# A change to a kernel

A Trainium2 kernel in Tile for eight cores. Each change is traced through the code before it is run; then its result is given, and at the end why.

## The inputs

From the reference program:

~~~python
D_MODEL = 1024
BATCH = 1
SEQ = 512
DEPTH = 2
N_MIXERS = 2
N_RET = (DEPTH + 1) // 2
N_FOX = DEPTH // 2
D_PLE = 256
D_FF = 2816
EPS = 1e-6
RET_DK = 256
RET_HEADS = D_MODEL // RET_DK
RET_DV = 2 * RET_DK
RET_CHUNK = 128
ROPE_BASE = 10000.0
RET_IN = RET_HEADS * (2 * RET_DK + 2 * RET_DV)
FOX_DH = 64
FOX_HEADS = D_MODEL // FOX_DH
FOX_BLOCK = 128
FOX_IN = 3 * FOX_HEADS * FOX_DH + FOX_HEADS
kernel_name = "hybrid_retention_forgetting_attention_macaron"
_drawn_inputs = setup_float32
def setup_float32(seed: int = 0) -> dict:
    key = jax.random.key(0)
    ks = jax.random.split(key, 14)
    f32 = jnp.float32
    nrm = lambda k, shape, fan: jax.random.normal(k, shape, f32) * (fan ** -0.5)
    return {
        "x": jax.random.normal(ks[0], (BATCH, SEQ, D_MODEL), f32),
        "p": jax.random.normal(ks[1], (DEPTH, BATCH, SEQ, D_PLE), f32),
        "norm_w": 1.0 + 0.02 * jax.random.normal(ks[2], (DEPTH, 4, D_MODEL), f32),
        "ffn_w_in": nrm(ks[3], (DEPTH, 2, D_MODEL, 2 * D_FF), D_MODEL),
        "ffn_w_out": nrm(ks[4], (DEPTH, 2, D_FF, D_MODEL), D_FF),
        "ret_w_in": nrm(ks[5], (N_RET, D_MODEL, RET_IN), D_MODEL),
        "ret_gn_w": 1.0 + 0.02 * jax.random.normal(ks[6], (N_RET, RET_HEADS, RET_DV), f32),
        "ret_w_out": nrm(ks[7], (N_RET, RET_HEADS * RET_DV, D_MODEL), RET_HEADS * RET_DV),
        "fox_w_in": nrm(ks[8], (N_FOX, D_MODEL, FOX_IN), D_MODEL),
        "fox_b_f": jax.random.uniform(ks[9], (N_FOX, FOX_HEADS), f32, 1.0, 4.0),
        "fox_w_out": nrm(ks[10], (N_FOX, D_MODEL, D_MODEL), D_MODEL),
        "ple_w_proj": nrm(ks[11], (DEPTH, D_PLE, D_MODEL), D_PLE),
        "ple_w_gate": nrm(ks[12], (DEPTH, D_MODEL, D_MODEL), D_MODEL),
        "final_norm_w": 1.0 + 0.02 * jax.random.normal(ks[13], (D_MODEL,), f32),
    }
def setup_float32(seed=0):
    import zlib
    import numpy as np
    out = dict(_drawn_inputs(seed))
    spreads = {}
    factors = {}
    for name, (base, spread) in spreads.items():
        noise = np.random.default_rng([zlib.crc32(name.encode()), seed]).standard_normal(out[name].shape)
        drawn = base * np.exp(spread * noise) if base else spread * noise
        out[name] = __import__('jax').numpy.asarray(drawn.astype(out[name].dtype))
    for name, factor in factors.items():
        out[name] = (out[name] * factor).astype(out[name].dtype)
    return out
def setup_inputs():
    return {k: jnp.asarray(v).astype(jnp.bfloat16) for k, v in setup_float32(0).items()}
~~~

## The kernel

This version passes the check below. Parts that the changes do not touch are left out, as marked.

~~~python
import numpy as np
import ml_dtypes
import concourse.bass as bass
from concourse import mybir
F32 = mybir.dt.float32
BF = mybir.dt.bfloat16
I32 = mybir.dt.int32
AF = mybir.ActivationFunctionType
# ... lines 9 to 15 stand in the diff
MAGIC = 0x5F3759DF
ALL = ("core_a", "core_b", "hbm")
def input_shard_spec():
    return {
        "ffn_w_out": (None, None, ALL, None),
        "ret_gn_w": (None, ("core_a", "core_b"), "hbm"),
        "ret_w_out": (None, ALL, None),
        "fox_b_f": (None, ALL),
        "fox_w_out": (None, ALL, None),
    }
def _tables():
    t = {}
    half = 128
    inv = (10000.0 ** (-np.arange(half, dtype=np.float32) / np.float32(half))).astype(np.float32)
# ... lines 30 to 34 left out
    dec = np.where(x[None] >= 0, np.exp(lg[:, None, None] * np.maximum(x, 0)[None]), 0.0) / 16.0
    t["dec"] = np.repeat(dec, 2, axis=0).astype(np.float32)
    sel = np.zeros((8, 128, 8), np.float32)
    for c in range(8):
        sel[c, :, (c // 2) * 2:(c // 2) * 2 + 2] = 1.0
    t["sel"] = sel
    t["ident"] = np.eye(128, dtype=np.float32)
    t["tri"] = (np.arange(128)[:, None] <= np.arange(128)[None, :]).astype(np.float32)
    t["nmask"] = np.where(np.arange(128)[None, :] <= np.arange(128)[:, None], 0.0, -1e30).astype(np.float32)
    ep = np.zeros((128, 128), np.float32)
    rem = np.float32(EPS)
    for i in range(3):
        pc = rem.astype(ml_dtypes.bfloat16).astype(np.float32)
        ep[i] = pc
        rem = np.float32(rem - pc)
# ... lines 50 to 55 left out
def kernel(tc, ins, outs):
# ... lines 57 to 60 left out
    dr = {
        "cos": nc.inline_tensor(tb["cos"], name="t_cos"),
        "sin": nc.inline_tensor(tb["sin"], name="t_sin"),
        "dec": nc.inline_tensor(tb["dec"], name="t_dec"),
        "sel": nc.inline_tensor(tb["sel"], name="t_sel"),
        "identf": nc.inline_tensor(tb["ident"], name="t_identf"),
        "identb": nc.inline_tensor(tb["ident"].astype(bf16), name="t_identb"),
        "tri": nc.inline_tensor(tb["tri"], name="t_tri"),
        "nmask": nc.inline_tensor(tb["nmask"].astype(bf16), name="t_nmask"),
        "eps": nc.inline_tensor(tb["eps"].astype(bf16), name="t_eps"),
        "sel6": nc.inline_tensor(tb["sel6"].astype(bf16), name="t_sel6"),
    }
    import contextlib
    es = contextlib.ExitStack()
    with es:
# ... lines 76 to 93 stand in the diff
        W = {}
        MB = 1 << 20
        queue = []
        key = [None]
        def ld(out, in_, nbytes):
            queue.append((out, in_, nbytes, key[0]))
        def need(k):
            last = max((i for i, q in enumerate(queue) if q[3] == k), default=-1)
            for _ in range(last + 1):
                o, i, n, _k = queue.pop(0)
                S.dma_start(out=o, in_=i)
        def pump(budget=None, after=None):
            while queue and (budget is None or budget > 0):
                o, i, n, _k = queue.pop(0)
                ins_ = S.dma_start(out=o, in_=i)
                if after is not None:
                    tc.add_manual_dep(ins_.ins, after.ins.name, mybir.DependencyInfo(
# ... lines 111 to 117 stand in the diff
            kk = 8 // split
            for i in range(split):
                for h in range(2):
                    ld(wi[:, h, kk * i:kk * i + kk, :],
                       src[:, kk * i:kk * i + kk, bass.ds(pid * 352 + 2816 * h, 352)], 0.69 * MB / split)
            wo = wt([128, 3, 1024], BF, "wo", 2)
            ld(wo[:, 0:2, :], ins["ffn_w_out"][l, j, 0:256, :].rearrange("(k p) d -> p k d", p=128), 0.5 * MB)
# ... lines 125 to 136 stand in the diff
        sel = wt([128, 8], F32, "sel")
        identf = wt([128, 128], F32, "identf")
        epsb = wt([128, 128], BF, "epsb")
        tri = wt([128, 128], F32, "tri")
        nmask = wt([128, 128], BF, "nmask")
        sel6 = wt([6, 2, 128], BF, "sel6")
        ld(epsb[:], dr["eps"][:], 0)
        key[0] = "ret"
        wr = wt([128, 8, 4, 256], BF, "big", 3)
        rs = ins["ret_w_in"][0].rearrange("(k p) f -> p k f", p=128)
        hd = pid // 2
        for k2 in range(2):
            ks = slice(4 * k2, 4 * k2 + 4)
            ld(wr[:, ks, 0, :], rs[:, ks, bass.ds(hd * 256, 256)], 0.25 * MB)
            ld(wr[:, ks, 1, :], rs[:, ks, bass.ds(hd * 256 + 1024, 256)], 0.25 * MB)
            ld(wr[:, ks, 2, :], rs[:, ks, bass.ds(pid * 256 + 2048, 256)], 0.25 * MB)
            ld(wr[:, ks, 3, :], rs[:, ks, bass.ds(pid * 256 + 4096, 256)], 0.25 * MB)
        ld(cos[:], dr["cos"][:], 0.25 * MB)
        ld(sin[:], dr["sin"][:], 0.25 * MB)
        ld(dec[:], dr["dec"][bass.ds(pid, 1)].rearrange("o p f -> (o p) f"), 0.25 * MB)
        ld(sel[:], dr["sel"][bass.ds(pid, 1)].rearrange("o p f -> (o p) f"), 0)
        ld(identf[:], dr["identf"][:], 0.06 * MB)
        gnw = wt([128, 2], BF, "gnw")
        for i in range(2):
            ld(gnw[:, i:i + 1], ins["ret_gn_w"][0, 0, 128 * i:128 * i + 128].rearrange("(p o) -> p o", o=1), 0)
        wro = wt([128, 2, 1024], BF, "wro")
        ld(wro[:], ins["ret_w_out"][0].rearrange("(k p) d -> p k d", p=128), 0.5 * MB)
        pump()
        load_ffn(0, 1)
        def load_ple(l):
# ... lines 167 to 175 stand in the diff
                ld(wg[:, 2 * i:2 * i + 2, :], src[:, 2 * i:2 * i + 2, :], 0.5 * MB)
            W["wg", l] = wg
            W["wpj", l] = wpj
            W["po", l] = po
        load_ple(0)
        wf = wt([128, 8, 386], BF, "wf")
        wfo = wt([128, 1024], BF, "wfo")
        bfc = wt([128, 2], BF, "bfc")
        def load_fox():
            key[0] = "fox"
            fs = ins["fox_w_in"][0].rearrange("(k p) f -> p k f", p=128)
            for i in range(3):
                ld(wf[:, :, 128 * i:128 * i + 128], fs[:, :, bass.ds(pid * 128 + 1024 * i, 128)], 0.4 * MB)
            ld(wf[:, :, 384:386], fs[:, :, bass.ds(pid * 2 + 3072, 2)], 0.1 * MB)
            ld(wfo[:], ins["fox_w_out"][0], 0.25 * MB)
            ld(bfc[:], ins["fox_b_f"][0:1, :].to_broadcast([128, 2]), 0)
            ld(tri[:], dr["tri"][:], 0.06 * MB)
            ld(nmask[:], dr["nmask"][:], 0.03 * MB)
            ld(sel6[:], dr["sel6"][:], 0)
        onesb = wt([128, 128], BF, "onesb")
        V.memset(onesb[:], 1.0)
        onesk = wt([128, 128], BF, "onesk")
        V.memset(onesk[:], 1.0 / 1024)
        onesf = wt([128, 128], F32, "onesf")
        V.memset(onesf[:], 1.0)
        def psA():
            return pp.tile([128, 512], F32, name="psA", bufs=4)
        def psO():
# ... lines 204 to 209 stand in the diff
            V.tensor_scalar(y[:].bitcast(I32), x.bitcast(I32), -0.5, float(MAGIC), op0=OP.mult, op1=OP.add)
            for it in range(iters):
                V.tensor_tensor(a[:], y[:], y[:], op=OP.mult)
                V.scalar_tensor_tensor(a[:], a[:], -0.5, x, op0=OP.mult, op1=OP.mult)
                V.scalar_tensor_tensor(out_ap if it == iters - 1 else y[:], a[:], 1.5, y[:], op0=OP.add, op1=OP.mult)
        nwT = wt([128, 9, 8], F32, "nwT")
# ... lines 216 to 253 stand in the diff
            def mv(self, k):
                return self.t[:, k, :]
        class XG:
            def __init__(self, t):
# ... lines 258 to 285 stand in the diff
            V.tensor_tensor(xn[:], hw[:], r[:].unsqueeze(1).to_broadcast([128, 8, TL]), op=OP.mult)
# ... lines 287 to 345 stand in the diff
                for gu in range(2):
                    for k in range(8):
                        P.matmul(pg[0:mm, gu * T:gu * T + T], wi[:, gu, k, 128 * m:128 * m + mm], X_.mv(k),
                                 start=(k == 0), stop=(k == 7))
# ... lines 350 to 357 stand in the diff
                kts.append((lambda dt, m=m, mm=mm: wo[0:mm, m, 128 * dt:128 * dt + 128], hid[0:mm, m, :]))
            yield from out_proj(s, kts, 0.25)
        kT = wt([128, 2, 512], BF, "kT")
        vR = wt([128, 4, 256], BF, "vR")
        gnh = wt([128, 2], F32, "gnh")
        def ret(s):
# ... lines 364 to 373 stand in the diff
                    for k in range(8):
                        P.matmul(p1[:, hf * T:hf * T + T], wr[:, k, i, 128 * hf:128 * hf + 128], X_.mv(k),
# ... lines 376 to 460 stand in the diff
        lf = wt([128, 4, 2], F32, "lf")
        pcs = wt([6, 512], BF, "pcs")
        def fox(s):
# ... lines 464 to 471 stand in the diff
                for k in range(8):
                    P.matmul(pq[:, i * T:i * T + T], wf[:, k, 128 * i:128 * i + 128], X_.mv(k),
# ... lines 474 to 620 stand in the diff
            done.add((s, name))
            if all((q, name) in done for q in range(NS)):
                if name == "ffn00":
                    load_ffn(1, 0)
                    load_fox()
                elif name == "ret":
                    ple_proj(0)
                    load_ple(1)
                elif name == "ffn01":
                    load_ffn(1, 1)
# ... lines 631 to 641 stand in the diff
                yield from norm_ag(s, l * 4 + 1)
                yield from (ret if l == 0 else fox)(s)
                mark(s, "ret" if l == 0 else "fox")
                yield from norm_ag(s, l * 4 + 2)
                yield from ffn(s, l, 1)
                mark(s, f"ffn{l}1")
                yield from ple(s, l)
                mark(s, f"ple{l}")
                if l == 0:
                    yield from norm_ag(s, 4)
                else:
                    yield from final(s)
        gens = [stream(s) for s in range(NS)]
        ready = [0.0] * NS
        urgent = [False] * NS
        t, last = 0.0, 0
        live = set(range(NS))
# ... lines 659 to 669 left out
~~~

## The check

Each version is built for the chip and then run in the instruction-level simulator with its race detector on. The run must end, and the outputs must be finite and agree with the reference within bounds. A version can fail by a data race, a semaphore race, a deadlock, NaN or inf, wrong values, a read of memory that it has not written, or a refusal by the build. The simulator fills memory that was never written with NaN and refuses most reads of bytes that still belong to an earlier tile. Tile gives a tile its slot at its first write; tiles of one tag take their slots in the order in which the code first writes them, while other ready work may be reordered; a deadlock over slots is found when the kernel is built. The race detector takes semaphore waits and drains, with what follows from them, as order. Queue order serves between TensorE's matmuls and transposes, except in the row-tile case below; on another engine it does not order a compute instruction's write after an earlier compute instruction's read, whatever the distance. It also counts as data races, when nothing orders them, two engines on one PSUM bank and 32-partition quadrant, reads included; two matmuls from different row tiles of one tiling mode into one bank and quadrant; and two Pool instructions in which different Q7 cores both read or both write the same 16 partitions, the cores being counted from each operand's start partition. A wait on an engine's compute instruction covers its earlier compute instructions. Most reads of SBUF or PSUM bytes last written under another tensor's name are refused, padding included.

## Change 1, to the kernel above

~~~diff
--- before.py
+++ after.py
@@ -9,7 +9,7 @@
 OP = mybir.AluOpType
 AX = mybir.AxisListType
 G = [list(range(8))]
-NS = 2
+NS = 4
 T = 512 // NS
 TL = T // 8
 EPS = 1e-6
@@ -76,18 +76,21 @@
         wp = es.enter_context(tc.sbuf_pool(name="wp", bufs=1))
         ap = es.enter_context(tc.sbuf_pool(name="ap", bufs=2))
         pp = es.enter_context(tc.psum_pool(name="pp", bufs=1))
-        pid = nc.sync.partition_id()
         V, A, P, S = nc.vector, nc.scalar, nc.tensor, nc.sync
         ET = mybir.EngineType
         es.enter_context(tc.manual_schedule(engines={ET.PE, ET.Activation, ET.DVE, ET.Pool, ET.SP}))
         def wt(shape, dt, name, bufs=1):
             return wp.tile(shape, dt, name=name, bufs=bufs)
         xt = wt([128, 4, 1024], BF, "big", 3)
-        xo = ap.tile([TL, NS, 1024], BF, name="xg0", bufs=1)
-        nw = ap.tile([9, 1024], BF, name="rota")
+        xo = wt([NS * TL, 1024], BF, "xo")
+        nw = wt([9, 1024], BF, "nw")
         identb = wt([128, 128], BF, "identb")
-        for t in range(2):
-            A.dma_start(out=xt[:, t, :], in_=ins["x"][0, 128 * t:128 * t + 128, :])
+        for t in range(1):
+            S.dma_start(out=xt[:, t, :], in_=ins["x"][0, 128 * t:128 * t + 128, :])
+        pid = nc.sync.partition_id()
+        warm = wt([128, 1], F32, "warm")
+        V.memset(warm[:], 0.0)
+        A.activation(warm[:], warm[:], AF.Tanh)
         A.dma_start(out=identb[:], in_=dr["identb"][:])
         A.dma_start(out=nw[0:8, :], in_=ins["norm_w"].rearrange("l n d -> (l n) d"))
         A.dma_start(out=nw[8:9, :], in_=ins["final_norm_w"].rearrange("(o d) -> o d", o=1))
@@ -111,7 +114,7 @@
                         mybir.DependencyClass.Sync, mybir.DependencyReason.DATA), reason="load pacing")
                 if budget is not None:
                     budget -= n
-        def load_ffn(l, j, split=1):
+        def load_ffn(l, j, split=2):
             key[0] = ("ffn", l, j)
             wi = wt([128, 2, 8, 352], BF, "wi", 2)
             src = ins["ffn_w_in"][l, j].rearrange("(k p) f -> p k f", p=128)
@@ -125,12 +128,15 @@
             ld(wo[0:96, 2, :], ins["ffn_w_out"][l, j, 256:352, :], 0.19 * MB)
             W["wi", l, j] = wi
             W["wo", l, j] = wo
-        load_ffn(0, 0, split=2)
+        load_ffn(0, 0)
+        for t in range(1, 4):
+            queue.insert(3 + t, (xt[:, t, :], ins["x"][0, 128 * t:128 * t + 128, :], 0, None))
+        def own(dst, src):
+            S_ = src.rearrange("(s c i) d -> s c i d", s=NS, i=TL)
+            for s in range(NS):
+                ld(dst[s * TL:s * TL + TL, :], S_[s, bass.ds(pid, 1)].rearrange("o i d -> (o i) d"), 0)
+        own(xo, ins["x"][0])
         pump()
-        for t in range(2, 4):
-            ld(xt[:, t, :], ins["x"][0, 128 * t:128 * t + 128, :], 0)
-        for s in range(NS):
-            ld(xo[:, s, :], ins["x"][0, bass.ds(pid * TL + s * T, TL), :], 0)
         cos = wt([128, 512], F32, "cos")
         sin = wt([128, 512], F32, "sin")
         dec = wt([128, 512], F32, "dec")
@@ -167,9 +173,8 @@
             key[0] = ("ple", l)
             wpj = wt([128, 2, 1024], BF, "wpj")
             ld(wpj[:], ins["ple_w_proj"][l].rearrange("(k p) d -> p k d", p=128), 0.5 * MB)
-            po = wt([TL, NS, 256], BF, "po")
-            for s in range(NS):
-                ld(po[:, s, :], ins["p"][l, 0, bass.ds(pid * TL + s * T, TL), :], 0)
+            po = wt([NS * TL, 256], BF, "po")
+            own(po, ins["p"][l, 0])
             wg = wt([128, 8, 1024], BF, "big", 3)
             src = ins["ple_w_gate"][l].rearrange("(k p) d -> p k d", p=128)
             for i in range(4):
@@ -204,6 +209,8 @@
             return pp.tile([128, 512], F32, name="psO", bufs=2)
         def psS():
             return pp.tile([128, 512], F32, name="psS", bufs=2)
+        def tick(inst):
+            pump(1, inst)
         def newton(out_ap, x, shape, tag, iters=2):
             y = ap.tile(shape, F32, name=f"ny{tag}")
             a = ap.tile(shape, F32, name=f"na{tag}")
@@ -216,38 +223,37 @@
         H = [wt([128, 8, TL], F32, f"h{s}") for s in range(NS)]
         ss0 = wt([128, 4], F32, "ss0")
         rst0 = wt([128, 4], F32, "rst0")
-        x0T = [ap.tile([128, 8, T], BF, name="xc") for s in range(NS)]
+        x0T = [ap.tile([128, 8, T], BF, name="xc", bufs=4) for s in range(NS)]
         def start_x(s):
-            nt = T // 128
-            for t in range(nt * s, nt * s + nt):
-                sqj = ap.tile([128, 1024], BF, name="rotb")
-                A.activation(sqj[:], xt[:, t, :], AF.Square, accum_out=ss0[:, t:t + 1])
+            sqj = ap.tile([128, 1024], BF, name="xa")
+            A.activation(sqj[:], xt[:, s, :], AF.Square, accum_out=ss0[:, s:s + 1])
             if s == 0:
                 pt = pp.tile([128, 8, 10], BF, name="psS", bufs=2)
                 for k in range(8):
                     P.transpose(pt[:, k, 0:9], nw[:, 128 * k:128 * k + 128], identb[0:9, 0:9])
                 V.tensor_copy(nwT[:], pt[:, :, 0:9].rearrange("p k n -> p n k"))
-            sl = slice(nt * s, nt * s + nt)
-            x = ap.tile([128, nt], F32, name="nx0")
+            sl = slice(s, s + 1)
+            x = ap.tile([128, 1], F32, name="nx0")
             V.tensor_scalar(x[:], ss0[:, sl], 1.0 / 1024, EPS, op0=OP.mult, op1=OP.add)
-            newton(rst0[:, sl], x[:], [128, nt], "t")
-            for t in range(nt * s, nt * s + nt):
-                xn = ap.tile([128, 1024], BF, name="rotb")
-                V.tensor_scalar(xn[:], xt[:, t, :], rst0[:, t:t + 1], None, op0=OP.mult)
-                px = pp.tile([128, 8, 128], BF, name="psA", bufs=4)
-                for k in range(8):
-                    P.transpose(px[:, k, :], xn[:, 128 * k:128 * k + 128], identb[:])
-                tt = t - nt * s
-                V.tensor_tensor(x0T[s][:, 0:4, 128 * tt:128 * tt + 128], px[:, 0:4, :],
-                                nwT[:, 0, 0:4].unsqueeze(2).to_broadcast([128, 4, 128]), op=OP.mult)
-                for k in range(4, 8):
-                    A.activation(x0T[s][:, k, 128 * tt:128 * tt + 128], px[:, k, :], AF.Copy,
-                                 scale=nwT[:, 0, k:k + 1])
-        def start_h(s):
-            ph = pp.tile([128, 8, TL], BF, name="psS", bufs=2)
+            newton(rst0[:, sl], x[:], [128, 1], "t")
+            xn = ap.tile([128, 1024], BF, name="xa")
+            V.tensor_scalar(xn[:], xt[:, s, :], rst0[:, sl], None, op0=OP.mult)
+            if s > 0:
+                yield 0.0, 3.0, True
+            px = pp.tile([128, 8, 128], BF, name="psA", bufs=4)
             for k in range(8):
-                P.transpose(ph[:, k, :], xo[:, s, 128 * k:128 * k + 128], identb[0:TL, 0:TL])
-            V.tensor_copy(H[s][:], ph[:])
+                P.transpose(px[:, k, :], xn[:, 128 * k:128 * k + 128], identb[:])
+            V.tensor_tensor(x0T[s][:, 0:4, :], px[:, 0:4, :],
+                            nwT[:, 0, 0:4].unsqueeze(2).to_broadcast([128, 4, 128]), op=OP.mult)
+            for k in range(4, 8):
+                A.activation(x0T[s][:, k, :], px[:, k, :], AF.Copy, scale=nwT[:, 0, k:k + 1])
+            yield 0.6, 0.8, False
+        def start_h():
+            ph = pp.tile([128, 8, NS * TL], BF, name="psS", bufs=2)
+            for k in range(8):
+                P.transpose(ph[:, k, :], xo[:, 128 * k:128 * k + 128], identb[0:NS * TL, 0:NS * TL])
+            for s in range(NS):
+                V.tensor_copy(H[s][:], ph[:, :, s * TL:s * TL + TL])
         class X0:
             def __init__(self, s):
                 self.t = x0T[s]
@@ -258,28 +264,23 @@
                 self.t = t
             def mv(self, k):
                 return self.t[:, :, k, :]
-            def flat(self, s):
-                c = ap.tile([128, 8, T], BF, name="xc")
-                V.tensor_copy(c[:].rearrange("p k (r t) -> p k r t", t=TL), self.t[:].rearrange("p r k t -> p k r t"))
+            def flat(self):
+                c = ap.tile([128, 8, T], BF, name="xc", bufs=4)
+                A.copy(c[:].rearrange("p k (r t) -> p k r t", t=TL), self.t[:].rearrange("p r k t -> p k r t"))
                 self.c = c
-            def st(self, k, t):
-                return self.c[:, k, 128 * t:128 * t + 128]
+            def st(self, k):
+                return self.c[:, k, :]
         X = [X0(s) for s in range(NS)]
-        SQ = {}
-        def norm_a(s, idx):
+        def norm(s, idx):
             h = H[s]
-            if s not in SQ:
-                sq = ap.tile([128, 2, 4 * TL], BF, name=f"sq{s}")
-                A.activation(sq[:].rearrange("p b f -> p (b f)"), h[:].rearrange("p k t -> p (k t)"), AF.Square)
-                SQ[s] = sq
+            sq = ap.tile([128, 8, TL], BF, name=f"sq{s}")
+            A.activation(sq[:], h[:], AF.Square)
             hw = ap.tile([128, 8, TL], F32, name=f"hw{s}")
             V.tensor_tensor(hw[:], h[:], nwT[:, idx, :].unsqueeze(2).to_broadcast([128, 8, TL]), op=OP.mult)
-            return SQ.pop(s), hw
-        def norm_b(s, sq, hw):
             ps = psS()
             P.matmul(ps[:, 0:TL], epsb[:], onesb[:, 0:TL], start=True, stop=False)
             for k in range(8):
-                P.matmul(ps[:, 0:TL], onesk[:], sq[:, k // 4, (k % 4) * TL:(k % 4 + 1) * TL], start=False, stop=(k == 7))
+                P.matmul(ps[:, 0:TL], onesk[:], sq[:, k, :], start=False, stop=(k == 7))
             r = ap.tile([128, TL], F32, name=f"rstd{s}")
             newton(r[:], ps[:, 0:TL], [128, TL], f"s{s}")
             xn = ap.tile([128, 8, TL], BF, name=f"xn{s}")
@@ -287,59 +288,48 @@
             return xn
         def norm_ag(s, idx):
             xg = ap.tile([128, 8, 8, TL], BF, name=f"xg{s}", bufs=1)
-            with tc.collective(replica_groups=G, shared_outs=[xg[:]], sems=1, stream=f"s{s}0") as cc:
-                sq, hw = norm_a(s, idx)
-                xn = norm_b(s, sq, hw)
+            with tc.collective(replica_groups=G, shared_outs=[xg[:]], sems=1, stream=f"s{s}") as cc:
+                xn = norm(s, idx)
                 (r,) = cc.sems
                 inc = cc.remote_dma_broadcast_einops(
                     xg[:].rearrange("p r k t -> p r (k t)"), xn[:].rearrange("p k t -> p (k t)"),
                     remote_sem=r, repeat="R p f -> S p R f")
                 cc.wait_inc(r, inc, acquire=[xg[:]])
             X[s] = XG(xg)
-            yield 0.3, 6.0, False
+            yield 0.3, 5.0, False
         def out_proj(s, kts, scale):
             nk = len(kts)
-            red = ap.tile([128, 2, 4, TL], BF, name=f"red{s}")
-            sq = ap.tile([128, 2, 4 * TL], BF, name=f"sq{s}")
-            for b in range(2):
-                part = ap.tile([128, 8, 4, TL], BF, name=f"part{s}{b}", bufs=1)
-                pss = [psO(), psO()]
-                for j0, j1 in ((0, max(1, nk - 1)), (max(1, nk - 1), nk)):
-                    for q in range(2):
-                        for i in range(2):
-                            for j in range(j0, j1):
-                                w, m = kts[j]
-                                P.matmul(pss[q][:, i * T:i * T + T], w(4 * b + 2 * q + i), m,
-                                         start=(j == 0 and i == 0), stop=(j == nk - 1), skip_group_check=True)
+            red = ap.tile([128, 8, TL], BF, name=f"red{s}")
+            part = ap.tile([128, 8, 8, TL], BF, name=f"part{s}", bufs=1)
+            pss = [psO(), psO()]
+            for j0, j1 in ((0, max(1, nk - 1)), (max(1, nk - 1), nk)):
                 for q in range(2):
-                    dst = part[:, :, 2 * q:2 * q + 2, :].rearrange("p r k t -> p k r t")
-                    src = pss[q][:].rearrange("p (k r t) -> p k r t", k=2, t=TL)
-                    if q == 0:
-                        A.activation(dst, src, AF.Copy, scale=scale)
-                    else:
-                        V.tensor_scalar(dst, src, scale, None, op0=OP.mult)
-                with tc.collective(replica_groups=G, shared_outs=[red[:, b]], shared_ins=[part[:]], sems=1,
-                                   stream=f"s{s}{b}") as cc:
-                    (r,) = cc.sems
-                    inc = cc.remote_dma_broadcast_einops(
-                        red[:, b].rearrange("p k t -> p (k t)"), part[:].rearrange("p r k t -> p r (k t)"),
-                        remote_sem=r, reduce="R p S f -> S p f", op=OP.add)
-                    cc.wait_inc(r, inc, acquire=[red[:, b]], acquire_for_writing=[part[:]])
-                if b == 0:
-                    yield 4 * nk * 0.131, 0.0, False
+                    for i in range(4):
+                        for j in range(j0, j1):
+                            w, m = kts[j]
+                            P.matmul(pss[q][:, i * T:i * T + T], w(4 * q + i), m,
+                                     start=(j == 0 and i == 0), stop=(j == nk - 1), skip_group_check=True)
+            for q in range(2):
+                dst = part[:, :, 4 * q:4 * q + 4, :].rearrange("p r k t -> p k r t")
+                sv = pss[q][:].rearrange("p (k r t) -> p k r t", k=4, t=TL)
+                if q == 0:
+                    A.activation(dst, sv, AF.Copy, scale=scale)
                 else:
-                    yield 4 * nk * 0.131, 4.2, True
-            for b in range(2):
-                hb = H[s][:, 4 * b:4 * b + 4, :]
-                add = V.tensor_tensor(hb, hb, red[:, b], op=OP.add)
-                A.activation(sq[:, b], hb, AF.Square)
-            pump(1.0 * MB, add)
-            SQ[s] = sq
+                    ev = V.tensor_scalar(dst, sv, scale, None, op0=OP.mult)
+            with tc.collective(replica_groups=G, shared_outs=[red[:]], shared_ins=[part[:]], sems=1, stream=f"s{s}") as cc:
+                (r,) = cc.sems
+                inc = cc.remote_dma_broadcast_einops(
+                    red[:].rearrange("p k t -> p (k t)"), part[:].rearrange("p r k t -> p r (k t)"),
+                    remote_sem=r, reduce="R p S f -> S p f", op=OP.add)
+                cc.wait_inc(r, inc, acquire=[red[:]], acquire_for_writing=[part[:]])
+            tick(ev)
+            yield 8 * nk * 0.066, 4.8, True
+            V.tensor_tensor(H[s][:], H[s][:], red[:], op=OP.add)
         def ffn(s, l, j):
             X_ = X[s]
             need(("ffn", l, j))
             wi, wo = W["wi", l, j], W["wo", l, j]
-            hid = ap.tile([128, 3, T], BF, name=f"hid{s}")
+            hid = ap.tile([128, 3, T], BF, name="hid")
             for m in range(3):
                 mm = 128 if m < 2 else 96
                 pg = psA()
@@ -350,8 +340,10 @@
                 th = ap.tile([128, T], F32, name="th")
                 A.activation(th[0:mm, :], pg[0:mm, 0:T], AF.Tanh, scale=0.5)
                 V.scalar_tensor_tensor(th[0:mm, :], th[0:mm, :], 1.0, pg[0:mm, 0:T], op0=OP.add, op1=OP.mult)
-                V.tensor_tensor(hid[0:mm, m, :], th[0:mm, :], pg[0:mm, T:2 * T], op=OP.mult)
-                yield 2.1, 0.0, False
+                ev = V.tensor_tensor(hid[0:mm, m, :], th[0:mm, :], pg[0:mm, T:2 * T], op=OP.mult)
+                if m == 0:
+                    tick(ev)
+                yield 1.05, 0.0, False
             kts = []
             for m in range(3):
                 mm = 128 if m < 2 else 96
@@ -364,10 +356,10 @@
             need("ret")
             X_ = X[s]
             c0 = s * T
-            nt = T // 128
             qT = ap.tile([128, 2, T], BF, name="qT")
             if s == 0:
                 V.tensor_scalar(gnh[:], gnw[:], 0.5, None, op0=OP.mult)
+            X_.flat()
             def rot(i, dst):
                 p1 = psA()
                 for hf in range(2):
@@ -376,85 +368,74 @@
                                  start=(k == 0), stop=(k == 7))
                 a = ap.tile([128, 2, T], F32, name="rota")
                 b = ap.tile([128, 2, T], F32, name="rotb")
-                pv = p1[:].rearrange("p (h t) -> p h t", t=T)
+                pv = p1[:, 0:2 * T].rearrange("p (h t) -> p h t", t=T)
                 V.tensor_tensor(a[:], pv, cos[:, c0:c0 + T].unsqueeze(1).to_broadcast([128, 2, T]), op=OP.mult)
                 V.tensor_tensor(b[:], pv, sin[:, c0:c0 + T].unsqueeze(1).to_broadcast([128, 2, T]), op=OP.mult)
-                nc.gpsimd.tensor_tensor(dst[0], a[:, 0, :], b[:, 1, :], op=OP.subtract)
-                nc.gpsimd.tensor_tensor(dst[1], a[:, 1, :], b[:, 0, :], op=OP.add)
+                V.tensor_tensor(dst[0], a[:, 0, :], b[:, 1, :], op=OP.subtract)
+                V.tensor_tensor(dst[1], a[:, 1, :], b[:, 0, :], op=OP.add)
             rot(0, [qT[:, 0, :], qT[:, 1, :]])
-            X_.flat(s)
-            yield 2.1, 0.0, False
+            yield 1.05, 0.0, False
             rot(1, [kT[:, 0, c0:c0 + T], kT[:, 1, c0:c0 + T]])
-            yield 2.1, 0.0, False
-            for t in range(nt):
-                pv = psO()
-                for k in range(8):
-                    P.matmul(pv[:, 0:256], X_.st(k, t), wr[:, k, 2, :], start=(k == 0), stop=(k == 7))
-                A.copy(vR[:, nt * s + t, :], pv[:, 0:256])
-            yield 2.1, 0.0, False
-            gs = ap.tile([128, 2, T], F32, name="gs")
+            yield 1.05, 0.0, False
+            pv = psA()
+            for k in range(8):
+                P.matmul(pv[:, 0:256], X_.st(k), wr[:, k, 2, :], start=(k == 0), stop=(k == 7))
+            A.copy(vR[:, s, :], pv[:, 0:256])
+            yield 1.05, 0.0, False
+            gs = ap.tile([128, 2, T], F32, name="gs", bufs=4)
             pg = psA()
             for m in range(2):
                 for k in range(8):
                     P.matmul(pg[:, m * T:m * T + T], wr[:, k, 3, 128 * m:128 * m + 128], X_.mv(k),
                              start=(k == 0), stop=(k == 7))
-            pgv = pg[:].rearrange("p (h t) -> p h t", t=T)
-            nk = nt * (s + 1)
-            sT = ap.tile([128, 4, T], BF, name="sT")
-            def score(kt):
-                lo = max(0, 128 * kt - c0)
-                ps = psA()
+            pgv = pg[:, 0:2 * T].rearrange("p (h t) -> p h t", t=T)
+            A.activation(gs[:], pgv, AF.Tanh, scale=0.5)
+            ps = psA()
+            for j in range(s + 1):
+                kt = s - j
                 for hf in range(2):
-                    P.matmul(ps[:, lo:T], kT[:, hf, 128 * kt:128 * kt + 128], qT[:, hf, lo:T],
+                    P.matmul(ps[:, j * T:j * T + T], kT[:, hf, 128 * kt:128 * kt + 128], qT[:, hf, :],
                              start=(hf == 0), stop=(hf == 1))
-                x0 = c0 + lo - 128 * kt
-                V.tensor_tensor(sT[:, kt, lo:T], ps[:, lo:T], dec[:, x0:x0 + T - lo], op=OP.mult)
-            for kt in range(nk):
-                score(kt)
-            A.activation(gs[:], pgv, AF.Tanh, scale=0.5)
+            sT = ap.tile([128, 4 * T], BF, name="sT")
+            ev = V.tensor_tensor(sT[:, 0:T * (s + 1)], ps[:, 0:T * (s + 1)], dec[:, 0:T * (s + 1)], op=OP.mult)
+            tick(ev)
             V.scalar_tensor_tensor(gs[:], gs[:], 1.0, pgv, op0=OP.add, op1=OP.mult)
-            yield 2.1 + 0.25 * nk, 0.5, False
-            ssl = ap.tile([128, nt], F32, name=f"ssl{s}")
-            ssa = ap.tile([128, 8, nt], F32, name=f"ssa{s}")
-            po = psO()
-            pov = po[:].rearrange("p (h t) -> p h t", t=T)
+            yield 1.05 + 0.13 * (s + 1), 0.8, False
+            ssl = ap.tile([128, 1], F32, name=f"ssl{s}")
+            ssa = ap.tile([128, 8, 1], F32, name=f"ssa{s}")
+            po = psA()
+            pov = po[:, 0:2 * T].rearrange("p (h t) -> p h t", t=T)
             sq = ap.tile([128, 2, T], BF, name="sqo")
-            for kt in range(nk):
-                lo = max(0, 128 * kt - c0)
-                for m in range(2):
-                    P.matmul(po[:, m * T + lo:m * T + T], vR[:, kt, 128 * m:128 * m + 128], sT[:, kt, lo:T],
-                             start=(kt == 0 and m == 0), stop=(kt == nk - 1), skip_group_check=True)
+            for m in range(2):
+                for j in range(s + 1):
+                    P.matmul(po[:, m * T:m * T + T], vR[:, s - j, 128 * m:128 * m + 128], sT[:, j * T:j * T + T],
+                             start=(j == 0), stop=(j == s))
             A.activation(sq[:], pov, AF.Square)
             for m in range(2):
                 V.scalar_tensor_tensor(gs[:, m, :], pov[:, m, :], gnh[:, m:m + 1], gs[:, m, :], op0=OP.mult, op1=OP.mult)
-            yield 0.25 * nk, 0.8, True
+            yield 0.13 * (s + 1), 0.7, True
             with tc.collective(replica_groups=G, shared_outs=[ssa[:]], sems=1, stream=f"s{s}") as cc:
                 pss = psS()
-                for t in range(nt):
-                    for m in range(2):
-                        P.matmul(pss[:, t:t + 1], sq[:, m, 128 * t:128 * t + 128], onesb[:, 0:1],
-                                 start=(m == 0), stop=(m == 1))
-                V.tensor_copy(ssl[:], pss[:, 0:nt])
+                for m in range(2):
+                    P.matmul(pss[:, 0:1], sq[:, m, :], onesb[:, 0:1], start=(m == 0), stop=(m == 1))
+                V.tensor_copy(ssl[:], pss[:, 0:1])
                 (r,) = cc.sems
                 inc = cc.remote_dma_broadcast_einops(ssa[:], ssl[:], remote_sem=r, repeat="R p f -> S p R f")
                 cc.wait_inc(r, inc, acquire=[ssa[:]])
-            yield 0.1, 3.0, True
-            sm = ap.tile([128, nt, 8], F32, name="ssm")
-            V.tensor_tensor(sm[:].rearrange("p t r -> p r t"), ssa[:], sel[:].unsqueeze(2).to_broadcast([128, 8, nt]), op=OP.mult)
-            sp = ap.tile([128, nt], F32, name="ssp")
+            yield 0.1, 3.2, True
+            sm = ap.tile([128, 8], F32, name="ssm")
+            V.tensor_tensor(sm[:], ssa[:].rearrange("p r o -> p (r o)"), sel[:], op=OP.mult)
+            sp = ap.tile([128, 1], F32, name="ssp")
             V.tensor_reduce(sp[:], sm[:], axis=AX.X, op=OP.add)
             V.tensor_scalar(sp[:], sp[:], 1.0 / 512, EPS, op0=OP.mult, op1=OP.add)
-            rr = ap.tile([128, nt], F32, name="rrr")
-            newton(rr[:], sp[:], [128, nt], "r")
+            rr = ap.tile([128, 1], F32, name="rrr")
+            newton(rr[:], sp[:], [128, 1], "r")
             yield 0.0, 2.3, True
             pb = psS()
-            for t in range(nt):
-                P.matmul(pb[:, 128 * t:128 * t + 128], rr[:, t:t + 1].to_broadcast([128, 128]), identf[:],
-                         start=True, stop=True)
+            P.matmul(pb[:, 0:128], rr[:, 0:1].to_broadcast([128, 128]), identf[:], start=True, stop=True)
             y = ap.tile([128, 2, T], BF, name="yT")
-            for m in range(2):
-                V.tensor_tensor(y[:, m, :], gs[:, m, :], pb[:, 0:T], op=OP.mult)
-            yield 0.6, 0.7, False
+            V.tensor_tensor(y[:], gs[:], pb[:, 0:T].unsqueeze(1).to_broadcast([128, 2, T]), op=OP.mult)
+            yield 0.3, 0.6, True
             yield from out_proj(s, [(lambda dt, m=m: wro[:, m, 128 * dt:128 * dt + 128], y[:, m, :]) for m in range(2)], 1.0)
         fkT = wt([128, 512], BF, "fkT")
         fv = wt([128, 4, 128], BF, "fv")
@@ -464,8 +445,8 @@
             need("fox")
             X_ = X[s]
             c0 = s * T
-            nt = T // 128
-            X_.flat(s)
+            n = T * (s + 1)
+            X_.flat()
             qT = ap.tile([128, T], BF, name="fqT")
             pq = psA()
             for i in range(2):
@@ -474,147 +455,131 @@
                              start=(k == 0), stop=(k == 7))
             V.tensor_copy(qT[:], pq[:, 0:T])
             A.activation(fkT[:, c0:c0 + T], pq[:, T:2 * T], AF.Copy, scale=0.125)
-            yield 2.1, 0.0, False
-            z = ap.tile([128, nt, 2], F32, name="fz")
-            for t in range(nt):
-                pv = psO()
-                for k in range(8):
-                    P.matmul(pv[:, 0:130], X_.st(k, t), wf[:, k, 256:386], start=(k == 0), stop=(k == 7))
-                V.tensor_tensor(z[:, t, :], pv[:, 128:130], bfc[:], op=OP.add)
-                V.tensor_copy(fv[:, nt * s + t, :], pv[:, 0:128])
-            e = ap.tile([128, nt, 2], F32, name="fe")
+            yield 1.05, 0.0, False
+            z = ap.tile([128, 2], F32, name="fz")
+            pv = psA()
+            for k in range(8):
+                P.matmul(pv[:, 0:130], X_.st(k), wf[:, k, 256:386], start=(k == 0), stop=(k == 7))
+            V.tensor_tensor(z[:], pv[:, 128:130], bfc[:], op=OP.add)
+            V.tensor_copy(fv[:, s, :], pv[:, 0:128])
+            e = ap.tile([128, 2], F32, name="fe")
             V.scalar_tensor_tensor(e[:], z[:], -1.0, z[:], op0=OP.mult, op1=OP.min)
             A.activation(e[:], e[:], AF.Exp)
-            A.activation(e[:], e[:], AF.Ln, bias=1.0)
-            ls = lf[:, nt * s:nt * s + nt, :]
-            V.scalar_tensor_tensor(ls, z[:], 0.0, e[:], op0=OP.min, op1=OP.subtract)
-            yield 1.1, 4.0, True
+            yl = ap.tile([128, 2], F32, name="fyl")
+            ex = ap.tile([128, 2], F32, name="fex")
+            V.tensor_scalar(yl[:], e[:], -0.307, 1.0, op0=OP.mult, op1=OP.add)
+            V.tensor_tensor(yl[:], yl[:], e[:], op=OP.mult)
+            for it in range(2):
+                A.activation(ex[:], yl[:], AF.Exp, scale=-1.0)
+                V.scalar_tensor_tensor(ex[:], e[:], 1.0, ex[:], op0=OP.add, op1=OP.mult)
+                V.scalar_tensor_tensor(yl[:], ex[:], -1.0, yl[:], op0=OP.add, op1=OP.add)
+            V.scalar_tensor_tensor(lf[:, s, :], z[:], 0.0, yl[:], op0=OP.min, op1=OP.subtract)
+            yield 0.53, 4.0, True
             pc = psS()
-            for t in range(nt):
-                g = nt * s + t
-                for j in range(g + 1):
-                    P.matmul(pc[:, 2 * t:2 * t + 2], tri[:] if j == g else onesf[:], lf[:, j, :],
-                             start=(j == 0), stop=(j == g))
-            pt3 = ap.tile([128, nt, 2, 3], BF, name="pt3")
-            rem = ap.tile([128, nt, 2], F32, name="frem")
-            pcv = pc[:, 0:2 * nt].rearrange("p (t h) -> p t h", h=2)
-            V.tensor_scalar(rem[:], pcv, -1.0, None, op0=OP.mult)
+            for j in range(s + 1):
+                P.matmul(pc[:, 0:2], tri[:] if j == s else onesf[:], lf[:, j, :], start=(j == 0), stop=(j == s))
+            pt3 = ap.tile([128, 2, 3], BF, name="pt3")
+            rem = ap.tile([128, 2], F32, name="frem")
+            V.tensor_scalar(rem[:], pc[:, 0:2], -1.0, None, op0=OP.mult)
             for i in range(3):
-                V.tensor_copy(pt3[:, :, :, i], rem[:])
+                V.tensor_copy(pt3[:, :, i], rem[:])
                 if i < 2:
-                    V.tensor_tensor(rem[:], rem[:], pt3[:, :, :, i], op=OP.subtract)
+                    V.tensor_tensor(rem[:], rem[:], pt3[:, :, i], op=OP.subtract)
             yield 0.3, 1.7, True
             pr = pp.tile([6, T], BF, name="psS", bufs=2)
-            for t in range(nt):
-                P.transpose(pr[:, 128 * t:128 * t + 128], pt3[:, t, :, :].rearrange("p h i -> p (h i)"), identb[:])
+            P.transpose(pr[:], pt3[:].rearrange("p h i -> p (h i)"), identb[:])
             V.tensor_copy(pcs[:, c0:c0 + T], pr[:])
-            yield 0.2, 0.6, True
-            pes = {}
-            units = [(t, h) for t in range(nt) for h in range(2)]
-            def qk(t, h):
-                n = 128 * (nt * s + t + 1)
+            yield 0.1, 0.6, False
+            pes = []
+            for h in range(2):
                 hs = slice(64 * h, 64 * h + 64)
                 ps = psA()
-                P.matmul(ps[:, 0:n], qT[hs, 128 * t:128 * t + 128], fkT[hs, 0:n], start=True, stop=False)
+                P.matmul(ps[:, 0:n], qT[hs, :], fkT[hs, 0:n], start=True, stop=False)
                 P.matmul(ps[:, 0:n], sel6[:, h, :], pcs[:, 0:n], start=False, stop=False)
                 P.matmul(ps[:, n - 128:n], identb[:], nmask[:], start=False, stop=True)
-                mx = ap.tile([128, 1], F32, name=f"fmx{s}")
+                mx = ap.tile([128, 1], F32, name="fmx")
                 V.tensor_reduce(mx[:], ps[:, 0:n], axis=AX.X, op=OP.max, negate=True)
-                pe = ap.tile([128, 512], BF, name=f"fpe{s}", bufs=4)
-                sm = ap.tile([128, 1], F32, name=f"fsm{s}", bufs=4)
+                pe = ap.tile([128, 512], BF, name="fpe", bufs=4)
+                sm = ap.tile([128, 1], F32, name="fsm", bufs=4)
                 A.activation(pe[:, 0:n], ps[:, 0:n], AF.Exp, bias=mx[:], accum_out=sm[:])
-                pes[t, h] = (pe, sm)
-            def nrm(t, h):
-                n = 128 * (nt * s + t + 1)
-                pe, sm = pes[t, h]
+                pes.append((pe, sm))
+            yield 0.3 + 0.27 * (s + 1), 1.5, False
+            for pe, sm in pes:
                 V.reciprocal(sm[:], sm[:])
                 V.tensor_scalar(pe[:, 0:n], pe[:, 0:n], sm[:], None, op0=OP.mult)
-            def av(t, h):
-                qt = nt * s + t
+            pts = []
+            for h, (pe, sm) in enumerate(pes):
+                pT = pp.tile([128, 4, 128], BF, name="psA", bufs=4)
+                for j in range(s + 1):
+                    P.transpose(pT[:, j, :], pe[:, 128 * j:128 * j + 128], identb[:])
+                pTs = ap.tile([128, 4, 128], BF, name="fpT")
+                if h == 0:
+                    A.copy(pTs[:, 0:s + 1, :], pT[:, 0:s + 1, :])
+                else:
+                    ev = V.tensor_copy(pTs[:, 0:s + 1, :], pT[:, 0:s + 1, :])
+                    tick(ev)
+                pts.append(pTs)
+            yield 0.13 * (s + 1), 0.6, False
+            oT = ap.tile([128, T], BF, name="foT")
+            po = psA()
+            for h in range(2):
                 hs = slice(64 * h, 64 * h + 64)
-                pe, sm = pes[t, h]
-                pT = pp.tile([128, 4, 128], BF, name="psA", bufs=4)
-                for j in range(qt + 1):
-                    P.transpose(pT[:, j, :], pe[:, 128 * j:128 * j + 128], identb[:])
-                pTs = ap.tile([128, 4, 128], BF, name=f"fpT{s}")
-                if h == 0:
-                    A.copy(pTs[:, 0:qt + 1, :], pT[:, 0:qt + 1, :])
-                else:
-                    V.tensor_copy(pTs[:, 0:qt + 1, :], pT[:, 0:qt + 1, :])
-                return pTs
-            oT = ap.tile([128, T], BF, name="foT")
-            def av2(t, pts):
-                qt = nt * s + t
-                po = psS()
-                for h in range(2):
-                    hs = slice(64 * h, 64 * h + 64)
-                    for j in range(qt + 1):
-                        P.matmul(po[hs, 0:128], fv[:, j, hs], pts[h][:, j, :], start=(j == 0), stop=(j == qt))
-                V.tensor_copy(oT[:, 128 * t:128 * t + 128], po[:, 0:128])
-            for h in range(2):
-                qk(0, h)
-            yield 0.7, 0.0, True
-            for h in range(2):
-                qk(1, h)
-            for h in range(2):
-                nrm(0, h)
-            yield 0.7, 1.0, True
-            pts = [av(0, h) for h in range(2)]
-            for h in range(2):
-                nrm(1, h)
-            yield 0.4, 0.5, True
-            av2(0, pts)
-            pts = [av(1, h) for h in range(2)]
-            yield 0.6, 0.5, True
-            av2(1, pts)
-            yield 0.3, 0.5, False
+                for j in range(s + 1):
+                    P.matmul(po[hs, 0:128], fv[:, j, hs], pts[h][:, j, :], start=(j == 0), stop=(j == s))
+            V.tensor_copy(oT[:], po[:, 0:128])
+            yield 0.13 * (s + 1), 0.5, False
             yield from out_proj(s, [(lambda dt: wfo[:, 128 * dt:128 * dt + 128], oT[:])], 1.0)
         proj = {}
+        NT = NS * TL
         def ple_proj(l):
             need(("ple", l))
-            pj = wt([128, 8, NS, TL], F32, "pj")
-            pT = ap.tile([128, 2, NS, TL], BF, name="pTs")
-            ps = pp.tile([128, 2, NS, TL], BF, name="psS", bufs=2)
-            for s in range(NS):
-                for k in range(2):
-                    P.transpose(ps[:, k, s, :], W["po", l][:, s, 128 * k:128 * k + 128], identb[0:TL, 0:TL])
+            pj = wt([128, 8, NT], F32, "pj")
+            pT = ap.tile([128, 2, NT], BF, name="pTs")
+            ps = pp.tile([128, 2, NT], BF, name="psS", bufs=2)
+            for k in range(2):
+                P.transpose(ps[:, k, :], W["po", l][:, 128 * k:128 * k + 128], identb[0:NT, 0:NT])
             V.tensor_copy(pT[:], ps[:])
             pm = psS()
             for m in range(8):
                 for k in range(2):
-                    P.matmul(pm[:, m * NS * TL:(m + 1) * NS * TL], W["wpj", l][:, k, 128 * m:128 * m + 128],
-                             pT[:, k, :, :], start=(k == 0), stop=(k == 1))
-            V.tensor_scalar(pj[:].rearrange("p m s t -> p (m s t)"), pm[:, 0:8 * NS * TL], 0.5, None, op0=OP.mult)
+                    P.matmul(pm[:, m * NT:(m + 1) * NT], W["wpj", l][:, k, 128 * m:128 * m + 128],
+                             pT[:, k, :], start=(k == 0), stop=(k == 1))
+            V.tensor_scalar(pj[:].rearrange("p m t -> p (m t)"), pm[:, 0:8 * NT], 0.5, None, op0=OP.mult)
             proj[l] = pj
         def ple(s, l):
-            sq, hw = norm_a(s, l * 4 + 3)
-            xn = norm_b(s, sq, hw)
-            yield 0.3, 2.4, True
+            xn = norm(s, l * 4 + 3)
+            yield 0.3, 2.9, True
             pg = psS()
             for m in range(8):
                 for k in range(8):
                     P.matmul(pg[:, m * TL:m * TL + TL], W["wg", l][:, k, 128 * m:128 * m + 128], xn[:, k, :],
                              start=(k == 0), stop=(k == 7))
-            th = ap.tile([128, 8, TL], F32, name=f"pth{s}")
+            th = ap.tile([128, 8, TL], F32, name="pth")
             A.activation(th[:], pg[:, 0:8 * TL].rearrange("p (m t) -> p m t", t=TL), AF.Tanh, scale=0.5)
-            V.scalar_tensor_tensor(th[:], th[:], 1.0, proj[l][:, :, s, :], op0=OP.add, op1=OP.mult)
+            V.scalar_tensor_tensor(th[:], th[:], 1.0, proj[l][:, :, s * TL:s * TL + TL], op0=OP.add, op1=OP.mult)
             V.tensor_tensor(H[s][:], H[s][:], th[:], op=OP.add)
-            yield 1.8, 1.2, True
+            yield 1.8, 0.8, True
         def final(s):
-            sq, hw = norm_a(s, 8)
-            fa = wt([TL, 8, 1024], BF, "big", 3)
-            with tc.collective(replica_groups=G, shared_outs=[fa[:]], sems=1, stream=f"s{s}") as cc:
-                xn = norm_b(s, sq, hw)
-                pf = pp.tile([TL, 1024], BF, name="psS", bufs=2)
-                for k in range(8):
-                    P.transpose(pf[:, 128 * k:128 * k + 128], xn[:, k, :], identb[:])
-                fo = ap.tile([TL, 1024], BF, name="rota")
-                V.tensor_copy(fo[:, 0:512], pf[:, 0:512])
-                A.copy(fo[:, 512:], pf[:, 512:])
-                (r,) = cc.sems
-                inc = cc.remote_dma_broadcast_einops(fa[:], fo[:], remote_sem=r, repeat="R p f -> S p R f")
-                cc.wait_inc(r, inc, acquire=[fa[:]])
-            S.dma_start(out=out[0, s * T:s * T + T, :].rearrange("(r p) d -> p r d", p=TL), in_=fa[:])
+            yield from norm_ag(s, 8)
+            fo = ap.tile([128, 1024], BF, name="xa")
+            c = ap.tile([128, 8, T], BF, name="xc", bufs=4)
+            for b in range(2):
+                ks = slice(4 * b, 4 * b + 4)
+                cv = c[:, ks, :].rearrange("p k (r t) -> p k r t", t=TL)
+                xv = X[s].t[:, :, ks, :].rearrange("p r k t -> p k r t")
+                if b == 0:
+                    V.tensor_copy(cv, xv)
+                else:
+                    A.copy(cv, xv)
+            for b in range(2):
+                pf = pp.tile([128, 512], BF, name="psA", bufs=4)
+                for k in range(4):
+                    P.transpose(pf[:, 128 * k:128 * k + 128], c[:, 4 * b + k, :], identb[:])
+                if b == 0:
+                    A.copy(fo[:, 0:512], pf[:])
+                else:
+                    V.tensor_copy(fo[:, 512:1024], pf[:])
+                S.dma_start(out=out[0, s * T:s * T + T, 512 * b:512 * b + 512], in_=fo[:, 512 * b:512 * b + 512])
             yield 1.0, 0.0, False
         done = set()
         def mark(s, name):
@@ -631,11 +596,11 @@
                 elif name == "ple0":
                     ple_proj(1)
         def stream(s):
-            start_x(s)
-            yield 1.0, 0.0, False
-            if s == NS - 1:
-                for q in range(NS):
-                    start_h(q)
+            if s > 0:
+                yield 0.0, 4.0 * s - 2.0, True
+            yield from start_x(s)
+            if s == 1:
+                start_h()
             for l in range(2):
                 yield from ffn(s, l, 0)
                 mark(s, f"ffn{l}0")
~~~

### Trace

**Step 1. Hunks, in order.**
- `NS = 4`: T=128, TL=16.
- Prologue: `xo` is [64,1024] and `nw` is [9,1024], both in `wp`. The first `xt` load goes on SP, `pid` is read after it, and a `warm` Tanh is added.
- `load_ffn`: split 2 always. `queue.insert` places the other `xt` loads, and `own` loads `xo` and `po` ([64,256]).
- `tick` pumps one load behind an instruction.
- `x0T`: tag `xc`, four slots. `start_x` is now a generator using tag `xa`, and `start_h` transposes 64 rows at once.
- `flat` moves to ScalarE. `norm` merges two helpers.
- Collectives use one stream per s. `out_proj` has one `part`, one `red` and four column groups per bank.
- `ffn`: `hid` is shared by all streams.
- `ret`: one 128-token tile, rotation on VectorE, `gs` with four slots.
- `fox`: one tile; Ln becomes a Newton iteration; `fpe`, `fpT`, `fsm`, `fmx` are shared.
- `ple`: flat 64-token projection. `final` gathers in transposed form. `stream` staggers its starts.

**Step 2. Prologue loads.** Is every byte of `xt`, `xo` and `nw` written before it is read? `load_ffn(0, 0)` queues 4 pieces of wi and 2 of wo. The inserts land at 4, 5 and 6, followed by four `own` rows, and `pump()` issues them all. For s=3, `own` writes partitions 48 to 63 from token 384+16·pid, which is the ordering (s c i) with c=8. `nw` gets rows 0:8 and 8:9, and its transposes read nine rows. `warm` is memset before the Tanh. `pid` is assigned before `load_ffn` uses it. Closed.

**Step 3. H before its first use.** `start_h` runs in stream 1, while stream 0 adds into `H[0]` after its first reduce. Taking yields as cost, latency and urgency, stream 0 runs `start_x` to 0.6 and is ready at 1.4. It reaches the out_proj yield near 6.1 and resumes near 10.9. Stream 1 wakes near 2.6, again near 6.5, and resumes near 7.9, where `start_h()` runs. The write is traced about 3 µs ahead. The picking loop is left out, so this order is inferred. `ph` is 8·64·2 = 1024 bytes, inside one bank, with pairs aligned.

**Step 4. Tag `xa`.** Slots go sqj0, xn0, sqj1, xn1, sqj2, xn2. xn1 stays live over `yield 0.0, 3.0, True`. Stream 2 starts near 6.6 and stream 1 transposes near 6.5. Even in the other order, xn2 would wait at most on transposes whose input is already written, so that pair alone forms no cycle.

**Step 5. PSUM groups in `out_proj`.** For q=0, `start=(j == 0 and i == 0)` holds only at i=0, j=0. The Trainium skill's PSUM page says `first_mm` clears the bits of the whole bank over the written quadrants. So i=1..3 at j=0 find clear bits and overwrite, and later j add. With nk=3, pass (0,2) and then (2,3) add correctly. With nk=1 the second range is empty. Four groups times 128 fp32 fill 512 columns exactly. `part[:, :, 4q:4q+4, :]` receives (k r t) in matching order.

**Step 6. Retention indices.** At s=2, j=0..2 gives kt=2,1,0, written at columns 0, 128 and 256. The old decay offset was c0-128·kt = 128·j, so `dec[:, 0:T * (s + 1)]` agrees. `po` uses `vR[:, s - j]` with the same j. Each group in a bank ends before the next one starts. `ssm` multiplies [128,8] by `sel` and reduces to [128,1]. `pb` gives rr[n] on every row. VectorE takes only one PSUM input in each of these instructions.

**Step 7. Fox numerics.** Does the Ln replacement hold? With e=1, y0=0.693. With e=0.5, y0=0.4233 against 0.4055, an error of 0.0178. One step y+(1+e)exp(-y)-1 leaves about 1.6e-4 and the second about 1e-8. `lf` is min(z,0)-yl, as before. The cumulative sum uses tri at j=s and ones otherwise. Each head's `ps` receives a 64-row, a 6-row and a 128-row matmul in its own bank, so two row tiles of one mode never share a bank.

**Step 8. Reads across streams.** Stream s reads `kT`, `vR`, `fkT`, `fv`, `lf` and `pcs` of earlier streams. Starts are staggered by about 4 µs and the step lists are alike, so the earlier stream should be traced first. `proj[0]` is made only when all four streams have marked "ret", and stream 0 reads it in `ple`. Stream 0 has roughly 18 µs of latency between its mark and that read, while stream 3 may lag by a similar amount. The left-out loop decides this; it stays open.

**Step 9. Shared two-slot tags.** `hid`, ret's `qT`, `sT`, `rrr`, `fqT`, `pt3` and `fpT` have two slots for four streams.
- PSUM tiles are not held over any yield: each is evacuated in its own step, so psA, psO and psS rotate freely.
- `gs`, held longest in ret, and `xc` have four slots.
- `fqT` is written in fox's first step and read in the fifth, across latencies of 4.0, 1.7 and 0.6, about 8.3 µs in all. A third stream entering within that time would park VectorE on a matmul traced later, which could close a cycle. PE work between streams (ffn about 4.7 µs each) spreads streams 0 and 2 by roughly 10 µs or more, so two live copies are likely but three are not shown.
- `fpT` uses both slots per stream over 0.6 µs. An overlap of two streams waits only on matmuls whose inputs exist, provided nothing else comes between.

**Step 10. Pumped loads.** ffn10's `wi` reuses a slot only after all streams marked "ffn00". `wpj` and `po` for l=1 are queued after `ple_proj(0)` has been traced. `wg` of l=1 takes the slot of `xt`, which is long read. `need` comes before each use in `ffn`, `ret`, `fox` and `ple_proj`. A load's added wait is on an earlier VectorE instruction, so it closes no cycle unless that instruction, or work ahead of it, is parked on work traced later.

**Step 11. Collectives and final.** `xg` and `part` have one slot each per stream, and their wait lines `acquire=[xg[:]]` and `acquire_for_writing=[part[:]]` are kept. `final` rebuilds [channel, token], transposes to [token, channel] and stores both halves of `fo`, each after its copy. `fo` is written in full. SBUF totals roughly 190 KB against about 208 KiB, well outside the 5 KiB margin.

**Step 12. Weighing.** No certain fault appears in shapes, banks or arithmetic. The main exposure is trace order: `fqT` with two slots (a deadlock at build) and `proj[0]` before stream 3's mark. Both rest on the left-out loop. The riskiest new access is stream 0's add into `H[0]`, closed by `if s == 1: start_h()`, which comes about 3 µs earlier in the modelled order. A pass is forecast with moderate confidence, with a slot deadlock as the next likeliest end.

Verdict before the run: it passes the check (chance of passing: 57 in 100).

### Result

The version passed the check.

## Why change 1 passed

A near version read memory that it had not written, or went out of bounds:

~~~text
concourse.bass_interp.WorkerFailure: Worker process crashed during simulation: 1 (exit code 1), 2 (exit code 1), 3 (exit code 1), 4 (exit code 1), 5 (exit code 1), 6 (exit code 1), 7 (exit code 1), 8 (exit code 1)
Worker 1 raised RuntimeError: Attempt to read data for sbuf tensor h0_177 (id: 37) accessed memory that's uninitialized
(The other workers' errors are in this exception's `raised`, and on stderr.)
~~~

From that version to this one:

~~~diff
--- before.py
+++ after.py
@@ -600,5 +600,5 @@
                 yield 0.0, 4.0 * s - 2.0, True
             yield from start_x(s)
-            if s == NS - 1:
+            if s == 1:
                 start_h()
             for l in range(2):
~~~

The easiest break is `H[0]`, which is first written by `start_h()` and first read by stream 0's `V.tensor_tensor(H[s][:], H[s][:], red[:], op=OP.add)`. Tile takes dependencies from the order in which the code issues instructions, so the copy into `H[0]` must be issued before that add.

From the printed yields, stream 0 reaches its add near 0.6+0.8+3·1.05+1.584+4.8 = 10.9. Stream 1 may wake at 2.0, waits 3.0, then yields 0.6 and 0.8. It therefore reaches `if s == 1:` no earlier than 6.4, with room for PE work of other streams. The picking loop is left out, so these are estimates.

The near version differs only in `if s == NS - 1:`, which is 3 here. Stream 3 wakes at 10.0, and with 3.0, 0.6 and 0.8 it reaches `start_h()` at 14.4 or later, after the add. Its run stopped on `h0_177` "uninitialized", most likely that add's read of `H[0]`. The kernel before the change had the same line, but with `NS = 2` it meant stream 1, with no staggered start.

The deciding rule, that a read of unwritten bytes is refused, comes from the check and the message; the order is estimated from the printed yields, and the message bears it out.

On a chip. No chip run of this version is shown, and a pass in the simulator leaves that open.

The trace in hindsight. The forecast was right. Step 3 decided it: it names the add into `H[0]` and closes it with `if s == 1`, though the order rested on the left-out loop.

Step 1, "pumps one load behind an instruction": false. `pump(1, inst)` subtracts `n`, so loads queued with 0 bytes do not spend the budget and several can go.

Step 8, "roughly 18 µs of latency": the latencies are 5.0+4.8+2.9 = 12.7; 18.03 needs the 5.33 of costs as well.

Step 9 says "latencies of 4.0, 1.7 and 0.6, about 8.3 µs in all"; those sum to 6.3, and 8.28 includes costs.

Step 11 measures against "the 5 KiB margin", which neither the check nor the printed code names.

The run settles the open doubts of steps 8 and 9: `proj[0]` was ready and `fqT` caused no deadlock. Both rested on the left-out loop.

To carry over. When a kernel that interleaves streams gains streams or staggered starts, check which stream's step issues each shared first write, and compare its issue time with the earliest stream's first read; a condition such as `s == NS - 1` moves with the count.
